# A change to a kernel

A Trainium2 kernel in Tile. Each change is traced through the code before it is run; then its result is given, and at the end why.

## The inputs

From the reference program:

~~~python
D_MODEL = 2048
BATCH = 1
SEQ = 1024
DEPTH = 1
NSA_HEADS = 16
NSA_GROUPS = 4
NSA_HEAD_DIM = 64
NSA_REP = NSA_HEADS // NSA_GROUPS
NSA_WIDTH = NSA_HEADS * NSA_HEAD_DIM
KV_WIDTH = NSA_GROUPS * NSA_HEAD_DIM
CMP_BLOCK = 32
CMP_STRIDE = 16
CMP_HIDDEN = 128
SEL_BLOCK = 64
SEL_TOPK = 8
WINDOW = 512
Q_BLOCK = 128
SSM_WIDTH = 1024
SSM_GROUP = 16
SSM_GROUPS = SSM_WIDTH // SSM_GROUP
SSM_STATE = 64
DT_MIN = 1e-3
DT_MAX = 1e-1
REL_BUCKETS = 32
REL_MAX_DIST = 128
DEEPNORM_ALPHA = (2 * DEPTH) ** 0.25
DEEPNORM_BETA = (8 * DEPTH) ** -0.25
LN_EPS = 1e-5
MASK_VALUE = -1e30
FORCE_VALUE = 1e4
IN_SPLITS = (NSA_WIDTH, 6 * KV_WIDTH, 3 * NSA_HEADS, NSA_WIDTH, SSM_WIDTH, SSM_WIDTH, D_MODEL, D_MODEL)
IN_WIDTH = sum(IN_SPLITS)
kernel_name = 'hybrid_nsa_s5_gated_block'
~~~

The reference program's inputs, by name, type and shape:

~~~text
x: float32 [1, 1024, 2048]
c: float32 [1, 2048]
w_ada: float32 [1, 2048, 6144]
b_ada: float32 [1, 6144]
w_in: float32 [1, 2048, 9776]
rel_bias: float32 [32, 16]
cmp_pos_k: float32 [1, 32, 64]
cmp_pos_v: float32 [1, 32, 64]
w_cmp_k1: float32 [1, 2048, 128]
w_cmp_k2: float32 [1, 128, 64]
w_cmp_v1: float32 [1, 2048, 128]
w_cmp_v2: float32 [1, 128, 64]
ssm_a_re: float32 [1, 64, 64]
ssm_a_im: float32 [1, 64, 64]
ssm_log_dt: float32 [1, 64]
ssm_b_re: float32 [1, 64, 64, 16]
ssm_b_im: float32 [1, 64, 64, 16]
ssm_c_re: float32 [1, 64, 16, 64]
ssm_c_im: float32 [1, 64, 16, 64]
ssm_d: float32 [1, 1024]
w_glu: float32 [1, 1024, 1024]
b_glu: float32 [1, 1024]
w_branch_nsa: float32 [1, 1024, 2048]
w_branch_ssm: float32 [1, 1024, 2048]
w_out: float32 [1, 2048, 2048]
ln_g: float32 [1, 2048]
ln_b: float32 [1, 2048]
~~~

## The kernel

This version passes the check below. Parts that the changes do not touch are left out, as marked.

~~~python
import math
from contextlib import ExitStack
import concourse.bass as bass
from concourse import mybir
F32 = mybir.dt.float32
F32R = mybir.dt.float32r
I32 = mybir.dt.int32
AF = mybir.ActivationFunctionType
ALU = mybir.AluOpType
AX = mybir.AxisListType
PSUM = bass.MemoryType.PSUM
DRAM = bass.MemoryType.DRAM
ADD, SUB, MUL, MAX, MIN = ALU.add, ALU.subtract, ALU.mult, ALU.max, ALU.min
D = 2048
T = 1024
KT = 16
H = 16
G = 4
NB = 8
ALPHA = 2.0 ** 0.25
EPS = 1e-5
NEG = 1e30
def hybrid_kernel(tc, A, out, dbg=None, stop=None):
    with ExitStack() as es:
        _hybrid(es, tc, A, out, dbg, stop)
def row_stats(nc, pool, st):
    V, S = nc.vector, nc.scalar
    mv = pool.tile([128, 2], F32, name="mv", tag="mv", bufs=2)
    V.bn_aggr(mv, st)
    v = pool.tile([128, 3], F32, name="rsd", tag="rsd", bufs=2)
    V.tensor_scalar(v[:, 0:1], mv[:, 1:2], EPS, None, op0=ADD)
    V.reciprocal(v[:, 1:2], v[:, 0:1])
    S.activation(v[:, 2:3], v[:, 1:2], AF.Sqrt)
    V.scalar_tensor_tensor(v[:, 1:2], v[:, 2:3], v[:, 2:3], v[:, 0:1], op0=MUL, op1=MUL)
    V.tensor_scalar(v[:, 1:2], v[:, 1:2], -0.5, 1.5, op0=MUL, op1=ADD)
    V.tensor_tensor(mv[:, 1:2], v[:, 2:3], v[:, 1:2], op=MUL)
    return mv
def _hybrid(es, tc, A, out, dbg, stop):
    nc = tc.nc
    V, S, P, PE = nc.vector, nc.scalar, nc.gpsimd, nc.tensor
    ld, st_ = nc.sync.dma_start, nc.gpsimd.dma_start
    rd = nc.gpsimd.dma_start
    def f(ap):
        return ap.bitcast(F32)
    dp = es.enter_context(tc.tile_pool(name="dram", bufs=1, space=DRAM))
    def scratch(name, shape):
        return dp.tile(shape, F32, name=name)
    us_d = [scratch(f"us_d{i}", [128, 8, 128]) for i in range(8)]
    y_d = [scratch(f"y_d{i}", [8, 16, 8, 128]) for i in range(8)]
    y2_d = [scratch(f"y2_d{i}", [128, T]) for i in range(8)]
    cin_d = [scratch(f"cin_d{i}", [128, 16, 64]) for i in range(4)]
    q_d = [scratch(f"q_d{i}", [4, 128, T]) for i in range(G)]
    k_d = [[scratch(f"k_d{w}_{g}", [2, 64, T]) for g in range(G)] for w in range(2)]
    v_d = [[[scratch(f"v_d{w}_{g}_{hf}", [128, 4, 128]) for hf in range(2)] for g in range(G)] for w in range(2)]
    za_d = [scratch(f"za_d{i}", [128, T]) for i in range(8)]
    zb_d = [scratch(f"zb_d{i}", [128, T]) for i in range(8)]
    ga_d = [scratch(f"ga_d{i}", [128, T]) for i in range(16)]
    gb_d = [scratch(f"gb_d{i}", [128, T]) for i in range(16)]
    gate_d = scratch("gate_d", [1, D])
    kcc_d = scratch("kcc_d", [2, 128, G, 64])
    vcc_d = scratch("vcc_d", [64, G, 128])
    tz_d = [scratch(f"tz_d{g}", [4, 128, 768]) for g in range(G)]
    ob_d = [[scratch(f"ob_d{hf}_{i}", [2, 128, 512]) for i in range(8)] for hf in range(2)]
    oa_d = [[scratch(f"oa_d{hf}_{g}", [2, 128, 2, 512]) for g in range(G)] for hf in range(2)]
    mb_d = [[scratch(f"mb_d{hf}_{i}", [128, 512]) for i in range(16)] for hf in range(2)]
    cst = es.enter_context(tc.tile_pool(name="cst", bufs=1))
    ident = cst.tile([128, 240], F32, name="ident")
    ld(ident, A["ident"])
    ones = cst.tile([128, 128], F32, name="ones")
    V.memset(ones, 1.0)
    cP = cst.tile([128, KT, 32], F32, name="cP")
    ld(cP, A["c"])
    bada = cst.tile([128, KT, 2], F32, name="bada")
    ld(bada, A["bada"])
    mods = cst.tile([128, KT, 2], F32, name="mods")
    gts = cst.tile([128, NB, 48], F32, name="gts")
    p1 = ExitStack()
    xh = p1.enter_context(tc.tile_pool(name="xh", bufs=32))
    wp = p1.enter_context(tc.tile_pool(name="wp", bufs=4))
    def w_unit(src):
        raw = wp.tile([128, 4, 128], F32, name="wraw", tag="wraw", bufs=2)
        ld(raw, src)
        hi = wp.tile([128, 4, 128], F32R, name="whi", tag="whi")
        S.copy(hi, raw)
        lo = wp.tile([128, 4, 128], F32R, name="wlo", tag="wlo")
        V.tensor_tensor(lo, raw, f(hi), op=SUB)
        return hi, lo
    hhi, hlo = [None] * KT, [None] * KT
    w_in = A["w_in"]
    def mm6(ps, k, hi, lo, ku):
        a = k == 0
        z = k == KT - 1
        for hf in range(2):
            c = slice(512 * hf, 512 * hf + 512)
            PE.matmul(ps[hf], hi[:, ku], hhi[k][:, c], start=a, stop=False)
            PE.matmul(ps[hf], hi[:, ku], hlo[k][:, c], start=False, stop=False)
        for hf in range(2):
            c = slice(512 * hf, 512 * hf + 512)
            PE.matmul(ps[hf], lo[:, ku], hhi[k][:, c], start=False, stop=z)
    stp = p1.enter_context(tc.tile_pool(name="st", bufs=3))
    def stage(dt=F32):
        return stp.tile([128, T], dt, name="stg", tag="stg")
    s0 = ExitStack()
    p0 = s0.enter_context(tc.tile_pool(name="p0", bufs=1))
    pp = s0.enter_context(tc.tile_pool(name="pp0", bufs=1, space=PSUM))
    xn = []
    for b in range(NB):
        t = xh.tile([128, T], F32, name=f"xa{b}", tag="xh"), xh.tile([128, T], F32, name=f"xb{b}", tag="xh")
        st6 = p0.tile([128, 4, 6], F32, name="st6", tag="st6", bufs=2)
# ... lines 110 to 114 left out
        for c in range(2):
            V.tensor_scalar(t[c], t[c], mv[:, 0:1], mv[:, 1:2], op0=SUB, op1=MUL)
        xn.append(t)
    xs = []
    for k in range(KT):
        t = (p0 if k == KT - 1 else xh).tile([128, T], F32, name=f"x{k}", tag="x15" if k == KT - 1 else "xh")
        for hf in range(2):
            tp = pp.tile([128, 512], F32, name="tp", tag="tp")
            for b in range(4):
                PE.transpose(tp[:, 128 * b:128 * b + 128], xn[4 * hf + b][k // 8][:, 128 * (k % 8):128 * (k % 8) + 128], ident[:, :128])
            S.copy(t[:, 512 * hf:512 * hf + 512], tp)
        xs.append(t)
    NS = 3
    acc = [[pp.tile([128, 512], F32, name="acc", tag="st", bufs=6) for _ in range(2)] for _ in range(NS)]
    units = [None] * NS
    for k in range(KT):
        mp = pp.tile([128, 512], F32, name="mp", tag="mp")
        for qd in range(4):
            wa = p0.tile([128, 4, 256], F32, name="wa", tag="wa", bufs=5)
            ld(wa, A["w_ss"][k][:, 4 * qd:4 * qd + 4])
            for kk in range(4):
                PE.matmul(mp[32 * kk:32 * kk + 32, :256], cP[:, 4 * qd + kk], wa[:, kk],
                          start=qd == 0, stop=qd == 3, tile_position=(0, 32 * kk))
        pm = p0.tile([128, 256], F32, name="pm", tag="pm", bufs=2)
        S.copy(pm, mp[:, :256])
        for i in range(2):
            PE.matmul(mp[:, 256 + i:257 + i], pm[:, 128 * i:128 * i + 128], ones[:, :1], start=True, stop=True)
        V.tensor_tensor(mods[:, k], mp[:, 256:258], bada[:, k], op=ADD)
        V.tensor_scalar(mods[:, k, 0:1], mods[:, k, 0:1], 1.0, None, op0=ADD)
        V.tensor_scalar(xs[k], xs[k], mods[:, k, 0:1], mods[:, k, 1:2], op0=MUL, op1=ADD)
        hhi[k] = xh.tile([128, T], F32R, name=f"hhi{k}", tag="xh")
        S.copy(hhi[k], xs[k])
        hlo[k] = xh.tile([128, T], F32R, name=f"hlo{k}", tag="xh")
        V.tensor_tensor(hlo[k], xs[k], f(hhi[k]), op=SUB)
        if k % 4 == 0:
            units = [w_unit(w_in[TILES["us"][i]][:, k:k + 4]) for i in range(NS)]
        for i in range(NS):
            mm6(acc[i], k, *units[i], k % 4)
    def ev_us(ps, i):
        s = stage()
        sv_ = s.rearrange("p (s m) -> p s m", s=8)
        for hf in range(2):
            S.copy(sv_[:, :, 64 * hf:64 * hf + 64], ps[hf].rearrange("p (m s) -> p s m", s=8))
        st_(us_d[i], sv_)
    for i in range(NS):
        ev_us(acc[i], i)
    s0.close()
    ps1 = p1.enter_context(tc.tile_pool(name="ps1", bufs=4, space=PSUM))
    pss_cm = tc.tile_pool(name="pss", bufs=4, space=PSUM)
    pss = pss_cm.__enter__()
    sc_cm = tc.tile_pool(name="sc", bufs=1)
    ssm = Ssm(nc, tc, A, sc_cm.__enter__(), ident, ld, rd, st_)
    def dense(wi, ev, *a):
        ps = [ps1.tile([128, 512], F32, name="dps", tag="d") for _ in range(2)]
        for u in range(4):
            hi, lo = w_unit(w_in[wi][:, 4 * u:4 * u + 4])
            for ku in range(4):
                mm6(ps, 4 * u + ku, hi, lo, ku)
        ev(ps, *a)
    def bank():
        return pss.tile([128, 512], F32, name="sps", tag="s")
    def ev_cin(ps, i):
        s = stage()
        v = s.rearrange("p (b m) -> p b m", b=16)
        for hf in range(2):
            S.copy(v[:, :, 32 * hf:32 * hf + 32], ps[hf].rearrange("p (m b) -> p b m", b=16))
        st_(cin_d[i], v)
    def ev_split(ps, scale):
        hi, lo = stage(F32R), stage(F32R)
        for hf in range(2):
            c = slice(512 * hf, 512 * hf + 512)
            S.mul(hi[:, c], ps[hf], scale)
            V.scalar_tensor_tensor(lo[:, c], ps[hf], scale, f(hi[:, c]), op0=MUL, op1=SUB)
        return f(hi), f(lo)
    def ev_q(ps, i):
        hi, lo = ev_split(ps, -0.125)
        for j in range(2):
            h = 2 * i + j
            st_(q_d[h // 4][h % 4, 0:64], hi[64 * j:64 * j + 64])
            st_(q_d[h // 4][h % 4, 64:128], lo[64 * j:64 * j + 64])
    def ev_k(ps, w, i):
        hi, lo = ev_split(ps, 1.0)
        for j in range(2):
            st_(k_d[w][2 * i + j][0], hi[64 * j:64 * j + 64])
            st_(k_d[w][2 * i + j][1], lo[64 * j:64 * j + 64])
    def ev_v(ps, w, i):
        s = stage()
        for hf in range(2):
            S.copy(s[:, 512 * hf:512 * hf + 512], ps[hf])
        for hf in range(2):
            tp = bank()
            for b in range(4):
                PE.transpose(tp[:, 128 * b:128 * b + 128], s[:, 512 * hf + 128 * b:512 * hf + 128 * b + 128], ident[:, :128])
            vt = stp.tile([128, 2, 4, 128], F32R, name="vt", tag="stg")
            tv = tp.rearrange("p (b g d) -> p g b d", b=4, g=2)
            S.copy(vt[:, :, :, 0:64], tv)
            V.tensor_tensor(vt[:, :, :, 64:128], tv, f(vt[:, :, :, 0:64]), op=SUB)
            for j in range(2):
                st_(v_d[w][2 * i + j][hf], f(vt[:, j]))
    def ev_silu2(ps, dst):
        s = stage()
        for hf in range(2):
            c = slice(512 * hf, 512 * hf + 512)
            S.activation(s[:, c], ps[hf], AF.Tanh, scale=0.5)
            V.scalar_tensor_tensor(s[:, c], s[:, c], 1.0, ps[hf], op0=ADD, op1=MUL)
        st_(dst, s)
    def ev_tanh(ps, dst):
        s = stage()
        for hf in range(2):
            S.activation(s[:, 512 * hf:512 * hf + 512], ps[hf], AF.Tanh, scale=0.5)
        st_(dst, s)
    def dense_ng():
        ps = [ps1.tile([128, 512], F32, name="dps", tag="d") for _ in range(2)]
        for u in range(4):
            raw = wp.tile([128, 4, 64], F32, name="wng", tag="wraw", bufs=2)
            ld(raw, A["w_ng"][:, 4 * u:4 * u + 4])
            hl = wp.tile([128, 4, 128], F32R, name="whl", tag="whi")
            S.copy(hl[:, :, 0:64], raw)
            V.tensor_tensor(hl[:, :, 64:128], raw, f(hl[:, :, 0:64]), op=SUB)
            for ku in range(4):
                k = 4 * u + ku
                for hf in range(2):
                    c = slice(512 * hf, 512 * hf + 512)
                    PE.matmul(ps[hf], hl[:, ku], hhi[k][:, c], start=k == 0, stop=False)
                    PE.matmul(ps[hf], hl[:, ku], hlo[k][:, c], start=False, stop=k == KT - 1)
        s = stage()
        low = stp.tile([64, T], F32, name="low", tag="stg")
        for hf in range(2):
            c = slice(512 * hf, 512 * hf + 512)
            S.copy(low[:, c], ps[hf][64:128])
            V.tensor_tensor(s[0:64, c], ps[hf][0:64], low[:, c], op=ADD)
        tp = bank()
        for b in range(NB):
            PE.transpose(tp[:, 64 * b:64 * b + 64], s[0:64, 128 * b:128 * b + 128], ident[0:64, 0:64])
        S.activation(gts, tp.rearrange("p (b c) -> p b c", b=NB)[:, :, 0:48], AF.Tanh, scale=0.5)
        V.tensor_scalar(gts, gts, 0.5, 0.5, op0=MUL, op1=ADD)
    with tc.tile_pool(name="t5", bufs=1) as t5:
        rb = t5.tile([32, H], F32, name="rb")
        ld(rb, A["rel_bias"])
        oh = t5.tile([32, 768], F32, name="oh")
        ld(oh, A["onehot"])
        mk = t5.tile([H, 768], F32, name="mk")
        ld(mk, A["dist_mask"][0:1, :].to_broadcast([H, 768]))
        ln = t5.tile([H, 768], F32, name="ln")
        for a, z in ((0, 512), (512, 768)):
            tp = bank()
            PE.matmul(tp[0:H, 0:z - a], rb, oh[:, a:z], start=True, stop=True)
            V.tensor_tensor(ln[:, a:z], tp[0:H, 0:z - a], mk[:, a:z], op=ADD)
        for g in range(G):
            st_(tz_d[g], ln[4 * g:4 * g + 4].unsqueeze(1).to_broadcast([4, 128, 768]))
    def gate_part(c):
        cs = slice(512 * c, 512 * c + 512)
        gp = bank()
        for k in range(KT):
            wg = gpl.tile([128, 512], F32, name="wg", tag="wg", bufs=2)
            ld(wg, A["w_gate"][k][:, cs])
            r = 32 * (k % 4)
            PE.matmul(gp[r:r + 32], cP[:, k], wg, start=k < 4, stop=k >= 12, tile_position=(0, r))
        t = gpl.tile([128, 512], F32, name="gp", tag="gp")
        S.copy(t, gp)
        b = gpl.tile([32, 512], F32, name="gb", tag="gb")
        ld(b, A["b_gate"][0:1, cs].to_broadcast([32, 512]))
        g2 = bank()
        PE.matmul(g2[0:32], ones[:, 0:32], t, start=True, stop=True)
        V.tensor_tensor(b, b, g2[0:32], op=ADD)
        st_(gate_d[:, cs], b[0:1])
    jobs = []
    for i in range(NS, 8):
        jobs.append((TILES["us"][i], ev_us, i))
    for n, i in (("kc", 0), ("kc", 1), ("vc", 2), ("vc", 3)):
        jobs.append((TILES[n][i % 2], ev_cin, i))
    for i in range(8):
        jobs.append((TILES["q"][i], ev_q, i))
    for n, w in (("ks", 0), ("kw", 1)):
        for i in range(2):
            jobs.append((TILES[n][i], ev_k, w, i))
    for n, w in (("vs", 0), ("vw", 1)):
        for i in range(2):
            jobs.append((TILES[n][i], ev_v, w, i))
    n_first = len(jobs)
    for i in range(8):
        jobs.append((TILES["za"][i], ev_silu2, za_d[i]))
    for i in range(16):
        jobs.append((TILES["ga"][i], ev_tanh, ga_d[i]))
    for i in range(16):
        jobs.append((TILES["gb"][i], ev_tanh, gb_d[i]))
    for i in range(8):
        jobs.append((TILES["zb"][i], ev_silu2, zb_d[i]))
    sp_cm = tc.tile_pool(name="sp", bufs=1)
    sp = sp_cm.__enter__()
    n = 0
    for b in range(8):
        for _ in range(3 if b == 0 else 2):
            dense(*jobs[n])
            n += 1
        ssm.block(sp, bank, b, us_d[b], y_d[b], y2_d[b], stage)
    sp_cm.__exit__(None, None, None)
    sc_cm.__exit__(None, None, None)
    while n < n_first:
        dense(*jobs[n])
        n += 1
    dense_ng()
    with tc.tile_pool(name="cp", bufs=1) as cp:
        compress(nc, cp, A, bank, cin_d, kcc_d, vcc_d, ld, rd, st_)
        for _ in range(3):
            dense(*jobs[n])
            n += 1
    with tc.tile_pool(name="gpl", bufs=1) as gpl:
        for c in range(4):
            gate_part(c)
            dense(*jobs[n])
            n += 1
    pss_cm.__exit__(None, None, None)
    env = dict(nc=nc, A=A, ld=ld, rd=rd, st=st_, ident=ident, gts=gts, k_d=k_d, v_d=v_d, kcc_d=kcc_d,
               vcc_d=vcc_d, q_d=q_d, za_d=za_d, tz_d=tz_d, oa_d=oa_d)
    if not stop:
        with tc.tile_pool(name="at", bufs=1) as ap, tc.tile_pool(name="aps", bufs=1, space=PSUM) as aps:
            att = Attention(env, ap, aps, 0, dict(pw=2, psl=2, pt=2, s=2, t=1, o=1))
            n0, units = n, 0
            for g in range(G):
                att.group(g)
                for qb in range(4):
                    att.unit(qb)
                    units += 1
                    while n < len(jobs) and n - n0 < units * (len(jobs) - n0) // 16:
                        dense(*jobs[n])
                        n += 1
        while n < len(jobs):
            dense(*jobs[n])
            n += 1
    p1.close()
    w2p = es.enter_context(tc.tile_pool(name="w2p", bufs=4))
    opd = es.enter_context(tc.tile_pool(name="opd", bufs=18))
    evp = es.enter_context(tc.tile_pool(name="evp", bufs=2))
    hb = cst.tile([128, 8], F32, name="hb")
    ld(hb, A["b_glu"])
    V.tensor_scalar(hb, hb, 0.5, None, op0=MUL)
    def split(pool, src, shape, tag, bufs):
        hi = pool.tile(shape, F32R, name=tag + "h", tag=tag + "h", bufs=bufs)
        S.copy(hi, src)
        lo = pool.tile(shape, F32R, name=tag + "l", tag=tag + "l", bufs=bufs)
        V.tensor_tensor(lo, src, f(hi), op=SUB)
        return hi, lo
    def product(ps, w, x):
        for u in range(2):
            raw = w2p.tile([128, 4, 128], F32, name="w2raw", tag="w2raw", bufs=3)
            ld(raw, w[:, 4 * u:4 * u + 4])
            hi, lo = split(w2p, raw, [128, 4, 128], "w2", 3)
            for j in range(4):
                k = 4 * u + j
                PE.matmul(ps, hi[:, j], x[k][0], start=k == 0, stop=False)
                PE.matmul(ps, hi[:, j], x[k][1], start=False, stop=False)
                PE.matmul(ps, lo[:, j], x[k][0], start=False, stop=k == 7)
    def ev(name, dt=F32, pool=None):
        return (pool or evp).tile([128, 512], dt, name=name, tag=name, bufs=2)
    def fetch(name, src, by=rd):
        t = ev(name)
        by(t, src)
        return t
    def operand(srcs):
        x = []
        for hi_, lo_ in srcs:
            p = [opd.tile([128, 512], F32R, name="op", tag="op") for _ in range(2)]
            rd(f(p[0]), hi_)
            rd(f(p[1]), lo_)
            x.append(p)
        return x
    halves = [slice(0, 512), slice(512, 1024)]
    def glu(psum, hf, gp):
        x = []
        for k in range(8):
            t = fetch("y2", y2_d[k][:, halves[hf]])
            hi = opd.tile([128, 512], F32R, name="op", tag="op")
            S.copy(hi, t)
            lo = opd.tile([128, 512], F32R, name="op", tag="op")
            V.tensor_tensor(lo, t, f(hi), op=SUB)
            x.append((hi, lo))
        for i in range(8):
            ps = psum()
            product(ps, A["w_glu"][i], x)
            y2 = fetch("y2", y2_d[i][:, halves[hf]])
            zb = fetch("ga", zb_d[i][:, halves[hf]])
            t = ev("t", pool=gp)
            S.activation(t, ps, AF.Tanh, bias=hb[:, i:i + 1], scale=0.5)
            V.scalar_tensor_tensor(t, t, 1.0, y2, op0=ADD, op1=MUL)
            V.tensor_tensor(t, t, zb, op=MUL)
            hi, lo = ev("hi", F32R, gp), ev("lo", F32R, gp)
            S.mul(hi, t, 0.25)
            V.scalar_tensor_tensor(lo, t, 0.25, f(hi), op0=MUL, op1=SUB)
            st_(ob_d[hf][i][0], f(hi))
            st_(ob_d[hf][i][1], f(lo))
            yield
    def branch_ssm(psum, hf):
        x = operand([(ob_d[hf][k][0], ob_d[hf][k][1]) for k in range(8)])
        for i in range(16):
            ps = psum()
            product(ps, A["w_bs"][i], x)
            gb = fetch("ga", gb_d[i][:, halves[hf]])
            V.scalar_tensor_tensor(gb, gb, 1.0, ps, op0=ADD, op1=MUL)
            st_(mb_d[hf][i], gb)
            yield
    def branch_nsa(psum, hf, mp):
        x = operand([(oa_d[hf][k // 2][0, :, k % 2], oa_d[hf][k // 2][1, :, k % 2]) for k in range(8)])
        m = []
        for i in range(16):
            ps = psum()
            product(ps, A["w_bn"][i], x)
            ga = fetch("ga", ga_d[i][:, halves[hf]])
            mb = fetch("y2", mb_d[hf][i])
            V.scalar_tensor_tensor(ga, ga, 1.0, ps, op0=ADD, op1=MUL)
            V.tensor_tensor(ga, ga, mb, op=ADD)
            hi = mp.tile([128, 512], F32R, name="m", tag="m")
            lo = mp.tile([128, 512], F32R, name="m", tag="m")
            S.mul(hi, ga, 0.5)
            V.scalar_tensor_tensor(lo, ga, 0.5, f(hi), op0=MUL, op1=SUB)
            m.append((hi, lo))
        return m
    with tc.tile_pool(name="at2", bufs=1) as ap, tc.tile_pool(name="aps2", bufs=1, space=PSUM) as aps:
        def psum_d():
            return aps.tile([128, 512], F32, name="d2", tag="d2", bufs=2)
        att = Attention(env, ap, aps, 1, dict(pw=8, psl=4, pt=3, s=3, t=2, o=1, q=2, pc=2, ot=2, k=2))
        def work():
            for hf in range(2):
                yield from glu(psum_d, hf, ap)
            for hf in range(2):
                yield from branch_ssm(psum_d, hf)
        w, n, units = work(), 0, 0
        for g in range(G):
            att.group(g)
            for qb in range(4, 8):
                att.unit(qb)
                units += 1
                while n < units * 48 // 16:
                    next(w)
                    n += 1
        for _ in w:
            pass
    mp = es.enter_context(tc.tile_pool(name="mp", bufs=32))
    tl = es.enter_context(tc.tile_pool(name="tl", bufs=1))
    ps3 = es.enter_context(tc.tile_pool(name="ps3", bufs=8, space=PSUM))
    def psum_e():
        return ps3.tile([128, 512], F32, name="e", tag="e")
    rows = {}
    for n in ("ln_g", "ln_b"):
        rows[n] = tl.tile([128, D], F32, name=n)
        ld(rows[n], A[n][0:1, :].to_broadcast([128, D]))
    gate = tl.tile([128, D], F32, name="gate")
    rd(gate, gate_d[0:1, :].to_broadcast([128, D]))
    def out_tokens(m, hf):
        r = [tl.tile([128, D], F32, name="r", tag="r", bufs=5) for _ in range(4)]
        stt = [tl.tile([128, 4, 6], F32, name="stt", tag="stt", bufs=5) for _ in range(4)]
        for c in range(4):
            cs = slice(512 * c, 512 * c + 512)
            acc = [psum_e() for _ in range(4)]
            for k in range(KT):
                raw = w2p.tile([128, 512], F32, name="wo", tag="w2raw", bufs=3)
                ld(raw, A["w_out"][k][:, cs])
                hi, lo = split(w2p, raw, [128, 512], "w2", 3)
                for b in range(4):
                    t = slice(128 * b, 128 * b + 128)
                    PE.matmul(acc[b], m[k][0][:, t], hi, start=k == 0, stop=False)
                    PE.matmul(acc[b], m[k][0][:, t], lo, start=False, stop=False)
                    PE.matmul(acc[b], m[k][1][:, t], hi, start=False, stop=k == KT - 1)
            for b in range(4):
                x = fetch("y2", A["x"][512 * hf + 128 * b:512 * hf + 128 * b + 128, cs], ld)
                V.tensor_tensor(r[b][:, cs], acc[b], gate[:, cs], op=MUL)
                V.scalar_tensor_tensor(r[b][:, cs], x, ALPHA, r[b][:, cs], op0=MUL, op1=ADD)
                V.bn_stats(stt[b][:, c], r[b][:, cs])
        for b in range(4):
            mv = row_stats(nc, tl, stt[b])
            nm = tl.tile([128, 1], F32, name="nm", tag="nm", bufs=2)
            V.tensor_scalar(nm, mv[:, 0:1], mv[:, 1:2], -1.0, op0=MUL, op1=MUL)
            for c in range(2):
                cs = slice(T * c, T * c + T)
                S.activation(r[b][:, cs], r[b][:, cs], AF.Identity, bias=nm, scale=mv[:, 1:2])
                V.tensor_tensor(r[b][:, cs], r[b][:, cs], rows["ln_g"][:, cs], op=MUL)
                (P if c else V).tensor_tensor(r[b][:, cs], r[b][:, cs], rows["ln_b"][:, cs], op=ADD)
                ld(out[512 * hf + 128 * b:512 * hf + 128 * b + 128, cs], r[b][:, cs])
    for hf in range(2):
        m = branch_nsa(psum_e, hf, mp)
        out_tokens(m, hf)
    if dbg:
        lists = dict(us=us_d, y=y_d, y2=y2_d, cin=cin_d, q=q_d, k=k_d[0] + k_d[1],
                     v=[x for w in range(2) for g in range(G) for x in v_d[w][g]], za=za_d, zb=zb_d, ga=ga_d, gb=gb_d,
                     kcc=[kcc_d], vcc=[vcc_d], tz=tz_d, oa=oa_d[0] + oa_d[1], ob=ob_d[0] + ob_d[1], mb=mb_d[0] + mb_d[1])
        for n, o in dbg.items():
            if n in lists:
                for i, t in enumerate(lists[n][:o.shape[0]]):
                    ld(o[i], t)
        if "gt" in dbg:
            ld(dbg["gt"], gts)
def compress(nc, cp, A, bank, cin_d, kcc_d, vcc_d, ld, rd, st_):
    V, S, PE = nc.vector, nc.scalar, nc.tensor
    NC = 63
    def f(ap):
        return ap.bitcast(F32)
    def split(name, src, shape):
        hi = cp.tile(shape, F32R, name=name + "h", tag=name + "h")
        lo = cp.tile(shape, F32R, name=name + "l", tag=name + "l")
        S.copy(hi, src)
        V.tensor_tensor(lo, src, f(hi), op=SUB)
        return hi, lo
    for kind in range(2):
        n = "kv"[kind]
        raw = cp.tile([128, 8, G, 66], F32, name="craw", tag="craw")
        V.memset(raw[:, :, :, 64:66], 0.0)
        for par in range(2):
            for g in range(G):
                rd(raw[64 * par:64 * par + 64, :, g, 0:64], cin_d[2 * kind + g // 2][64 * (g % 2):64 * (g % 2) + 64, par::2])
        t = split("ct", raw, [128, 8, G, 66])
        pos = cp.tile([128, 16], F32, name="cpos", tag="cpos")
        ld(pos, A["pos_" + n])
        hid = bank()
        pb = bank()
        for u in range(4):
            w = cp.tile([128, 4, 128], F32, name="cw1", tag="cw1")
            ld(w, A[f"w_{n}1"][:, 4 * u:4 * u + 4])
            wh, wl = split("cw", w, [128, 4, 128])
            for j in range(4):
                i = 4 * u + j
# ... lines 535 to 540 left out
        b = cp.tile([128, 1], F32, name="cb", tag="cb")
        S.copy(b, pb[:, 0:1])
        u_ = cp.tile([128, 256], F32, name="cu", tag="cu")
        V.tensor_scalar(u_, hid[:, :256], b, None, op0=ADD)
        z = cp.tile([128, 256], F32, name="cz", tag="cz")
        V.tensor_tensor(z, u_, u_, op=MUL)
        V.tensor_scalar(z, z, 0.044715, 1.0, op0=MUL, op1=ADD)
        V.tensor_tensor(z, z, u_, op=MUL)
        S.activation(z, z, AF.Tanh, scale=math.sqrt(2 / math.pi))
        V.tensor_scalar(u_, u_, 0.5, None, op0=MUL)
        hd = cp.tile([128, G, 64], F32, name="chd", tag="chd")
# ... lines 552 to 554 left out
        if kind == 0:
            w2 = cp.tile([128, 128], F32, name="cw2", tag="cw2")
            ld(w2, A["w_k2"])
            w2h, w2l = split("cw2", w2, [128, 128])
            hh, hl = split("chs", hd, [128, G, 64])
            o = bank()
            ov = o[:, :256]
            hh, hl = (x.rearrange("p g n -> p (g n)") for x in (hh, hl))
            PE.matmul(ov, w2h, hh, start=True, stop=False)
            PE.matmul(ov, w2h, hl, start=False, stop=False)
            PE.matmul(ov, w2l, hh, start=False, stop=True)
            for i, x in enumerate(split("cko", ov, [128, 256])):
                st_(kcc_d[i], f(x).rearrange("p (g n) -> p g n", g=G))
        else:
            w2 = cp.tile([128, 64], F32, name="cw2v", tag="cw2v")
            ld(w2, A["w_v2"])
            o = bank()
            for g in range(G):
                PE.matmul(o[0:64, 64 * g:64 * g + 64], hd[:, g], w2, start=True, stop=True)
            vo = cp.tile([64, G, 128], F32R, name="cvo")
            ov = o[0:64, :256].rearrange("p (g d) -> p g d", g=G)
            S.copy(vo[:, :, 0:64], ov)
            V.tensor_tensor(vo[:, :, 64:128], ov, f(vo[:, :, 0:64]), op=SUB)
            st_(vcc_d, f(vo))
class Attention:
    def __init__(self, env, pool, pspool, half, bufs):
        self.__dict__.update(env)
        self.pool, self.pspool, self.half, self.bufs = pool, pspool, half, bufs
        self.NK = 512 * (half + 1)
        self.fb = 1 + half
        self.BW0 = 0 if half else 128
        if half:
            self.selc = pool.tile([128, 4, 2, 16], F32, name="selc")
            self.ld(self.selc, self.A["sel_const"])
        else:
            self.rowm = pool.tile([128, 1], F32, name="rowm")
            self.ld(self.rowm, self.A["row_mask"])
        self.zero = pool.tile([128, 16], F32, name="zero16")
        self.nc.vector.memset(self.zero, 0.0)
    def tl(self, name, shape, dt=F32, kind=None, n=1):
        return self.pool.tile(shape, dt, name=name, tag=name, bufs=self.bufs.get(kind, n) if kind else n)
    def psum(self, tag):
        return self.pspool.tile([128, 512], F32, name="p" + tag, tag="p" + tag, bufs=self.bufs[tag])
    def group(self, g):
        V, rd, NK, half = self.nc.vector, self.rd, self.NK, self.half
        self.g = g
        def f(ap):
            return ap.bitcast(F32)
        self.KS, self.KW = [], []
        WW = 64 + NK + 64 * half
        for i in range(2):
            ks = self.tl(f"ks{i}", [128, NK], F32R, "k")
            kw = self.tl(f"kw{i}", [128, WW], F32R, "k")
            for r in range(2):
                rows = slice(64 * r, 64 * r + 64)
                rd(f(ks)[rows], self.k_d[0][g][i][:, :NK])
                rd(f(kw)[rows, 64:64 + NK], self.k_d[1][g][i][:, :NK])
            rd(f(kw)[:, 0:64], self.kcc_d[i, :, g])
            if half:
                rd(f(kw)[:, 64 + NK:], self.kcc_d[i, :, g])
            self.KS.append(ks)
            self.KW.append(kw)
        nb = NK // 128
        self.VS = self.tl("vs", [128, nb, 128], F32R, "kv")
        self.VW = self.tl("vw", [128, nb, 128], F32R, "kv")
        for hf in range(half + 1):
            rd(f(self.VS)[:, 4 * hf:4 * hf + 4], self.v_d[0][g][hf])
            rd(f(self.VW)[:, 4 * hf:4 * hf + 4], self.v_d[1][g][hf])
        self.VC = self.tl("vc", [64, 128], F32R, "kv")
        rd(f(self.VC), self.vcc_d[:, g])
        w = 640 - self.BW0
        self.BW = self.tl("bw", [128, 4, w], F32, "kv")
        t = self.tz_d[g]
        rd(self.BW, bass.AP(tensor=t.tensor, offset=t.offset + 127 + self.BW0, ap=[[767, 128], [768 * 128, 4], [1, w]]))
        self.BC = self.tl("bc", [128, 4, 120], F32, "kv")
        V.memset(self.BC[:, :, 0:48], 0.0)
        V.memset(self.BC[:, :, 63:120], NEG)
        V.tensor_copy(self.BC[:, :, 48:63], self.BW[:, :, 415 - self.BW0:640 - self.BW0:16])
    def scores(self, q, h, K, total, c0):
        PE = self.nc.tensor
        nch = -(-total // 512)
        base = -(-(total // nch) // 64) * 64
        out = []
        for c in range(nch):
            a, z = base * c, min(total, base * (c + 1))
            ps = self.psum("s")
            for i in range(2):
                PE.matmul(ps[:, :z - a], q[:, h], K[i][:, c0 + a:c0 + z], start=i == 0, stop=i == 1)
            out.append((a, z, ps))
        return out
    def unit(self, qb):
        nc, g, half = self.nc, self.g, self.half
        V, S, PE, P = nc.vector, nc.scalar, nc.tensor, nc.gpsimd
        rd, st_ = self.rd, self.st
        def f(ap):
            return ap.bitcast(F32)
# ... lines 651 to 659 left out
        ns = 128 * (qb + 1)
        nwi = 640 if half else 512
        npr = 1 if half else 2
        def reduce(slot, h, steps):
            for i, (p, b, o) in enumerate(steps):
                V.tensor_tensor_reduce(out=o, in0=p, in1=b, scale=1.0, scalar=3e38 if i == 0 else mn[:, h, slot + i - 1:slot + i],
                                       op0=ADD, op1=MIN, accum_out=mn[:, h, slot + i:slot + i + 1])
            return mn[:, h, slot + len(steps) - 1:slot + len(steps)]
# ... lines 668 to 671 left out
        O = self.psum("o")
        def compressed_and_window(h):
            w = pw[h] = self.tl("pw", [128, nwi], F32, "pw")
            cmp0 = 0 if qb <= 5 else 64 + self.NK
            key0 = 64 + 128 * max(0, qb - 4)
            lo = min(cmp0, key0)
            total = max(cmp0 + 64, key0 + nw) - lo
            sw = []
            for a, z, ps in self.scores(q, h, self.KW, total, lo):
# ... lines 681 to 685 left out
                if x < y:
                    b0 = 640 - nw - self.BW0 + x - key0
                    sw.append((ps[:, x - a:y - a], self.BW[:, h, b0:b0 + y - x], w[:, x - key0:y - key0]))
            m = reduce(1, h, sw)
            S.activation(w[:, :nw], w[:, :nw], AF.Exp, bias=m, scale=-1.0, accum_out=sums[:, h, 2:3])
        def select():
# ... lines 692 to 708 left out
            P.tensor_tensor(near.rearrange("p h (j k) -> p h j k", k=64),
                            self.BW[:, :, 384:640].rearrange("p h (j k) -> p h j k", k=64),
                            msk[:, 2 * qb - 2:2 * qb + 2].unsqueeze(1).unsqueeze(3).to_broadcast([128, 4, 4, 64]), op=ADD)
            return msk, near
        def selected(h):
            s = pS[h] = self.tl("psl", [128, self.NK], F32, "psl")
            steps = []
            for a, z, ps in self.scores(q, h, self.KS, ns, 0):
                y = min(z, far)
                if a < y:
                    k = (y - a) // 64
                    steps.append((ps[:, :y - a].rearrange("p (j k) -> p j k", k=64),
                                  msk[:, a // 64:y // 64].unsqueeze(2).to_broadcast([128, k, 64]),
                                  s[:, a:y].rearrange("p (j k) -> p j k", k=64)))
                x = max(a, far)
                if x < z:
                    if near is not None:
                        b = near[:, h, x - far:z - far]
                    else:
                        b0 = 640 - ns + x - self.BW0
                        b = self.BW[:, h, b0:b0 + z - x]
                    steps.append((ps[:, x - a:z - a], b, s[:, x:z]))
            m = reduce(4, h, steps)
            S.activation(s[:, :ns], s[:, :ns], AF.Exp, bias=m, scale=-1.0, accum_out=sums[:, h, 1:2])
        def flip(srcs, n):
            tp = self.psum("t")
            for i, x in enumerate(srcs):
                PE.transpose(tp[0:n, 128 * i:128 * i + 128], x, self.ident[:, :128])
            w = 128 * len(srcs)
            hi = self.tl("pth", [128, 256 * self.fb], F32R, "pt")
            lo = self.tl("ptl", [128, 256 * self.fb], F32R, "pt")
            S.copy(hi[0:n, :w], tp[0:n, :w])
            V.tensor_tensor(lo[0:n, :w], tp[0:n, :w], f(hi[0:n, :w]), op=SUB)
            return hi, lo
# ... lines 743 to 780 left out
        V.scalar_tensor_tensor(t, t, 0.5, za, op0=MUL, op1=MUL)
        hi = self.tl("oh", [128, 2, 128], F32R, "ot")
        lo = self.tl("ol", [128, 2, 128], F32R, "ot")
        S.copy(hi, t)
        V.tensor_tensor(lo, t, f(hi), op=SUB)
# ... lines 786 to 788 left out
def _tiles():
    t, o = {}, 0
    for n, c in (("q", 8), ("kc", 2), ("vc", 2), ("ks", 2), ("vs", 2), ("kw", 2), ("vw", 2),
                 ("za", 8), ("us", 8), ("zb", 8), ("ga", 16), ("gb", 16)):
        t[n] = list(range(o, o + c))
        o += c
    return t
TILES = _tiles()
class Ssm:
    def __init__(self, nc, tc, A, sc, ident, ld, rd, st_):
        self.nc, self.tc, self.A, self.sc = nc, tc, A, sc
        self.ident, self.ld, self.rd, self.st_ = ident, ld, rd, st_
        with tc.tile_pool(name="sct", bufs=1) as tp:
            self.tables(tp)
    def tables(self, tp):
        nc, sc, A, ld = self.nc, self.sc, self.A, self.ld
        V, S = nc.vector, nc.scalar
        n_ = [0]
        def t():
            n_[0] += 1
            return tp.tile([128, 32], F32, name=f"ss{n_[0]}")
        def tt(a, b, op, o=None):
            o = t() if o is None else o
            V.tensor_tensor(o, a, b, op=op)
            return o
        def ts(a, s1, op0, s2=None, op1=None, o=None):
            o = t() if o is None else o
            if op1 is None:
                V.tensor_scalar(o, a, s1, None, op0=op0)
            else:
                V.tensor_scalar(o, a, s1, s2, op0=op0, op1=op1)
            return o
        def stt(a, s, b, op0, op1, o=None):
            o = t() if o is None else o
            V.scalar_tensor_tensor(o, a, s, b, op0=op0, op1=op1)
            return o
        def exp(x):
# ... lines 826 to 835 left out
            e = tp.tile([128, 32], I32, name=f"ssi{n_[0]}")
# ... lines 837 to 840 left out
        def cmul(o, a, b):
            tt(tt(a[0], b[0], MUL), tt(a[1], b[1], MUL), SUB, o[0])
            tt(tt(a[0], b[1], MUL), tt(a[1], b[0], MUL), ADD, o[1])
# ... lines 844 to 848 left out
        _, dt = exp(ldt)
# ... lines 850 to 866 left out
        PW = [sc.tile([128, 32, 9], F32, name=f"pw{i}") for i in range(2)]
        V.memset(PW[0][:, :, 0], 1.0)
        V.memset(PW[1][:, :, 0], 0.0)
        ts(nr, 1.0, ADD, o=PW[0][:, :, 1])
# ... lines 871 to 874 left out
        RV = [sc.tile([128, 32, 8], F32, name=f"rv{i}") for i in range(2)]
# ... lines 876 to 882 left out
        F = [sc.tile([128, 32], F32, name=f"f{i}") for i in range(2)]
        tt(tt(tt(nr, ar, MUL), tt(li, ai, MUL), ADD), rd, MUL, F[0])
        tt(tt(tt(li, ar, MUL), tt(nr, ai, MUL), SUB), rd, MUL, F[1])
        rho = sc.tile([128, 32], F32, name="rho")
# ... lines 887 to 889 left out
        UP = [sc.tile([128, 32, 7], F32, name=f"up{i}") for i in range(2)]
# ... lines 891 to 900 left out
        dm = sc.tile([128, 16], F32, name="dmask")
        ld(dm, A["dmask"])
        self.PW, self.RV, self.F, self.rho, self.UP, self.dm = PW, RV, F, rho, UP, dm
    def block(self, sp, bank, b, us_d, y_d, y2_d, stage):
        nc, A, ld, rd, st_, ident = self.nc, self.A, self.ld, self.rd, self.st_, self.ident
        V, S, PE = nc.vector, nc.scalar, nc.tensor
        al = slice(4 * b, 4 * b + 4)
        def tl(tag, shape):
            return sp.tile(shape, F32, name=tag, tag=tag)
        def tt(o, a, c, op):
            V.tensor_tensor(o, a, c, op=op)
        U = tl("U", [128, 8, 128])
        for s in range(8):
            rd(U[16 * s:16 * s + 16], us_d[:, s, :].rearrange("(g c) m -> c g m", g=8))
        B = [tl(f"B{i}", [128, 4, 16]) for i in range(2)]
        C = [tl(f"C{i}", [128, 4, 16]) for i in range(2)]
# ... lines 917 to 932 left out
        def mid(a):
            return a.unsqueeze(2).to_broadcast(full)
        def last(a):
            return a.unsqueeze(3).to_broadcast(full)
        RV = [last(self.RV[i][:, al]) for i in range(2)]
        PW = [last(self.PW[i][:, al, 1:9]) for i in range(2)]
        E = [tl(f"e{i}", full) for i in range(2)]
# ... lines 940 to 945 left out
        W = [tl(f"v{i}", full) for i in range(2)]
# ... lines 947 to 958 left out
        ET = [tl(f"et{i}", [128, 4, 128]) for i in range(2)]
# ... lines 960 to 972 left out
        for hf in range(2):
# ... lines 974 to 979 left out
        X = [bank(), bank()]
# ... lines 981 to 985 left out
        R = [tl(f"rot{i}", [128, 4, 128]) for i in range(2)]
# ... lines 987 to 1020 left out
        Y = [bank(), bank()]
# ... lines 1022 to 1039 left out
        V.tensor_scalar(z, z, 0.044715, 1.0, op0=MUL, op1=ADD)
        tt(z, z, y, MUL)
        S.activation(z, z, AF.Tanh, scale=math.sqrt(2 / math.pi))
# ... lines 1043 to 1114 left out
def kernel(**inputs):
# ... lines 1116 to 1120 left out
    aps = {k[3:]: nc.dram_tensor(k, v.shape, mybir.dt.from_np(v.dtype), kind="ExternalInput").ap()
           for k, v in arrays.items()}
    out = nc.dram_tensor("out_0", (T, D), F32, kind="ExternalOutput").ap()
# ... lines 1124 to 1128 left out
~~~

## The check

Each version is built for the chip and then run in the instruction-level simulator with its race detector on. The run must end, and the outputs must be finite and agree with the reference within bounds. A version can fail by a data race, a semaphore race, a deadlock, NaN or inf, wrong values, a read of memory that it has not written, or a refusal by the build. The simulator fills memory that was never written with NaN and refuses most reads of bytes that still belong to an earlier tile. Tile gives a tile its slot at its first write; tiles of one tag take their slots in the order in which the code first writes them, while other ready work may be reordered; a deadlock over slots is found when the kernel is built.

## Change 1, to the kernel above

~~~diff
--- before.py
+++ after.py
@@ -20,6 +20,7 @@
 ALPHA = 2.0 ** 0.25
 EPS = 1e-5
 NEG = 1e30
+WPRI = 300
 def hybrid_kernel(tc, A, out, dbg=None, stop=None):
     with ExitStack() as es:
         _hybrid(es, tc, A, out, dbg, stop)
@@ -57,6 +58,7 @@
     ga_d = [scratch(f"ga_d{i}", [128, T]) for i in range(16)]
     gb_d = [scratch(f"gb_d{i}", [128, T]) for i in range(16)]
     gate_d = scratch("gate_d", [1, D])
+    m_d = [scratch(f"m_d{i}", [128, 512]) for i in range(16)]
     kcc_d = scratch("kcc_d", [2, 128, G, 64])
     vcc_d = scratch("vcc_d", [64, G, 128])
     tz_d = [scratch(f"tz_d{g}", [4, 128, 768]) for g in range(G)]
@@ -164,12 +166,15 @@
     pss = pss_cm.__enter__()
     sc_cm = tc.tile_pool(name="sc", bufs=1)
     ssm = Ssm(nc, tc, A, sc_cm.__enter__(), ident, ld, rd, st_)
+    side = iter(())
     def dense(wi, ev, *a):
         ps = [ps1.tile([128, 512], F32, name="dps", tag="d") for _ in range(2)]
         for u in range(4):
-            hi, lo = w_unit(w_in[wi][:, 4 * u:4 * u + 4])
+            with tc.high_priority(offset=WPRI):
+                hi, lo = w_unit(w_in[wi][:, 4 * u:4 * u + 4])
             for ku in range(4):
                 mm6(ps, 4 * u + ku, hi, lo, ku)
+            next(side, None)
         ev(ps, *a)
     def bank():
         return pss.tile([128, 512], F32, name="sps", tag="s")
@@ -262,35 +267,37 @@
             V.tensor_tensor(ln[:, a:z], tp[0:H, 0:z - a], mk[:, a:z], op=ADD)
         for g in range(G):
             st_(tz_d[g], ln[4 * g:4 * g + 4].unsqueeze(1).to_broadcast([4, 128, 768]))
-    def gate_part(c):
-        cs = slice(512 * c, 512 * c + 512)
-        gp = bank()
-        for k in range(KT):
-            wg = gpl.tile([128, 512], F32, name="wg", tag="wg", bufs=2)
-            ld(wg, A["w_gate"][k][:, cs])
-            r = 32 * (k % 4)
-            PE.matmul(gp[r:r + 32], cP[:, k], wg, start=k < 4, stop=k >= 12, tile_position=(0, r))
-        t = gpl.tile([128, 512], F32, name="gp", tag="gp")
-        S.copy(t, gp)
-        b = gpl.tile([32, 512], F32, name="gb", tag="gb")
-        ld(b, A["b_gate"][0:1, cs].to_broadcast([32, 512]))
-        g2 = bank()
-        PE.matmul(g2[0:32], ones[:, 0:32], t, start=True, stop=True)
-        V.tensor_tensor(b, b, g2[0:32], op=ADD)
-        st_(gate_d[:, cs], b[0:1])
+    def gate_steps(gpl):
+        for c in range(4):
+            cs = slice(512 * c, 512 * c + 512)
+            gp = bank()
+            for k in range(KT):
+                wg = gpl.tile([128, 512], F32, name="wg", tag="wg", bufs=2)
+                ld(wg, A["w_gate"][k][:, cs])
+                r = 32 * (k % 4)
+                PE.matmul(gp[r:r + 32], cP[:, k], wg, start=k < 4, stop=k >= 12, tile_position=(0, r))
+                yield
+            t = stp.tile([128, 512], F32, name="gp", tag="stg")
+            S.copy(t, gp)
+            b = stp.tile([32, 512], F32, name="gb", tag="stg")
+            ld(b, A["b_gate"][0:1, cs].to_broadcast([32, 512]))
+            g2 = bank()
+            PE.matmul(g2[0:32], ones[:, 0:32], t, start=True, stop=True)
+            V.tensor_tensor(b, b, g2[0:32], op=ADD)
+            st_(gate_d[:, cs], b[0:1])
     jobs = []
     for i in range(NS, 8):
         jobs.append((TILES["us"][i], ev_us, i))
     for n, i in (("kc", 0), ("kc", 1), ("vc", 2), ("vc", 3)):
         jobs.append((TILES[n][i % 2], ev_cin, i))
-    for i in range(8):
-        jobs.append((TILES["q"][i], ev_q, i))
     for n, w in (("ks", 0), ("kw", 1)):
         for i in range(2):
             jobs.append((TILES[n][i], ev_k, w, i))
     for n, w in (("vs", 0), ("vw", 1)):
         for i in range(2):
             jobs.append((TILES[n][i], ev_v, w, i))
+    for i in range(8):
+        jobs.append((TILES["q"][i], ev_q, i))
     n_first = len(jobs)
     for i in range(8):
         jobs.append((TILES["za"][i], ev_silu2, za_d[i]))
@@ -302,12 +309,15 @@
         jobs.append((TILES["zb"][i], ev_silu2, zb_d[i]))
     sp_cm = tc.tile_pool(name="sp", bufs=1)
     sp = sp_cm.__enter__()
+    side = gate_steps(sp)
     n = 0
     for b in range(8):
         for _ in range(3 if b == 0 else 2):
             dense(*jobs[n])
             n += 1
         ssm.block(sp, bank, b, us_d[b], y_d[b], y2_d[b], stage)
+    for _ in side:
+        pass
     sp_cm.__exit__(None, None, None)
     sc_cm.__exit__(None, None, None)
     while n < n_first:
@@ -316,14 +326,6 @@
     dense_ng()
     with tc.tile_pool(name="cp", bufs=1) as cp:
         compress(nc, cp, A, bank, cin_d, kcc_d, vcc_d, ld, rd, st_)
-        for _ in range(3):
-            dense(*jobs[n])
-            n += 1
-    with tc.tile_pool(name="gpl", bufs=1) as gpl:
-        for c in range(4):
-            gate_part(c)
-            dense(*jobs[n])
-            n += 1
     pss_cm.__exit__(None, None, None)
     env = dict(nc=nc, A=A, ld=ld, rd=rd, st=st_, ident=ident, gts=gts, k_d=k_d, v_d=v_d, kcc_d=kcc_d,
                vcc_d=vcc_d, q_d=q_d, za_d=za_d, tz_d=tz_d, oa_d=oa_d)
@@ -332,6 +334,9 @@
             att = Attention(env, ap, aps, 0, dict(pw=2, psl=2, pt=2, s=2, t=1, o=1))
             n0, units = n, 0
             for g in range(G):
+                while n < n0 + 2 * (g + 1):
+                    dense(*jobs[n])
+                    n += 1
                 att.group(g)
                 for qb in range(4):
                     att.unit(qb)
@@ -357,9 +362,10 @@
         return hi, lo
     def product(ps, w, x):
         for u in range(2):
-            raw = w2p.tile([128, 4, 128], F32, name="w2raw", tag="w2raw", bufs=3)
-            ld(raw, w[:, 4 * u:4 * u + 4])
-            hi, lo = split(w2p, raw, [128, 4, 128], "w2", 3)
+            with tc.high_priority(offset=WPRI):
+                raw = w2p.tile([128, 4, 128], F32, name="w2raw", tag="w2raw", bufs=3)
+                ld(raw, w[:, 4 * u:4 * u + 4])
+                hi, lo = split(w2p, raw, [128, 4, 128], "w2", 3)
             for j in range(4):
                 k = 4 * u + j
                 PE.matmul(ps, hi[:, j], x[k][0], start=k == 0, stop=False)
@@ -413,9 +419,8 @@
             V.scalar_tensor_tensor(gb, gb, 1.0, ps, op0=ADD, op1=MUL)
             st_(mb_d[hf][i], gb)
             yield
-    def branch_nsa(psum, hf, mp):
+    def branch_nsa(psum, hf):
         x = operand([(oa_d[hf][k // 2][0, :, k % 2], oa_d[hf][k // 2][1, :, k % 2]) for k in range(8)])
-        m = []
         for i in range(16):
             ps = psum()
             product(ps, A["w_bn"][i], x)
@@ -423,10 +428,14 @@
             mb = fetch("y2", mb_d[hf][i])
             V.scalar_tensor_tensor(ga, ga, 1.0, ps, op0=ADD, op1=MUL)
             V.tensor_tensor(ga, ga, mb, op=ADD)
+            yield ga
+    def merged(mp, srcs):
+        m = []
+        for t in srcs:
             hi = mp.tile([128, 512], F32R, name="m", tag="m")
             lo = mp.tile([128, 512], F32R, name="m", tag="m")
-            S.mul(hi, ga, 0.5)
-            V.scalar_tensor_tensor(lo, ga, 0.5, f(hi), op0=MUL, op1=SUB)
+            S.mul(hi, t, 0.5)
+            V.scalar_tensor_tensor(lo, t, 0.5, f(hi), op0=MUL, op1=SUB)
             m.append((hi, lo))
         return m
     with tc.tile_pool(name="at2", bufs=1) as ap, tc.tile_pool(name="aps2", bufs=1, space=PSUM) as aps:
@@ -438,13 +447,16 @@
                 yield from glu(psum_d, hf, ap)
             for hf in range(2):
                 yield from branch_ssm(psum_d, hf)
+            for i, t in enumerate(branch_nsa(psum_d, 0)):
+                st_(m_d[i], t)
+                yield
         w, n, units = work(), 0, 0
         for g in range(G):
             att.group(g)
             for qb in range(4, 8):
                 att.unit(qb)
                 units += 1
-                while n < units * 48 // 16:
+                while n < units * 64 // 16:
                     next(w)
                     n += 1
         for _ in w:
@@ -491,7 +503,7 @@
                 (P if c else V).tensor_tensor(r[b][:, cs], r[b][:, cs], rows["ln_b"][:, cs], op=ADD)
                 ld(out[512 * hf + 128 * b:512 * hf + 128 * b + 128, cs], r[b][:, cs])
     for hf in range(2):
-        m = branch_nsa(psum_e, hf, mp)
+        m = merged(mp, branch_nsa(psum_e, 1) if hf else (fetch("ga", x) for x in m_d))
         out_tokens(m, hf)
     if dbg:
         lists = dict(us=us_d, y=y_d, y2=y2_d, cin=cin_d, q=q_d, k=k_d[0] + k_d[1],
~~~

### Trace

1. Hunks in the diff's order.
 - `WPRI = 300`, a Python constant.
 - `m_d`: 16 DRAM tiles [128, 512].
 - `dense`: `w_unit` goes under `tc.high_priority(offset=WPRI)` (tags wraw, whi, wlo), and `next(side, None)` follows each of the four units.
 - `gate_part` becomes the generator `gate_steps`: tag wg is now in the pool passed in, `gp`/`gb` move to tag stg, and banks come from tag s.
 - Jobs: q moves behind k and v.
 - `side = gate_steps(sp)`, drained before `sp` closes.
 - The three dense calls beside `compress` and the `gpl` block go.
 - Attention half 0: dense calls before each `att.group(g)`.
 - `product`: weight load and split under high priority.
 - `branch_nsa` yields `ga`; `merged` does the final split.
 - `work` gains 16 steps that store `m_d`; the quota is 64. The tail reads `m_d` for half 0.

2. `side` binding. `dense` reads `side` from the enclosing `_hybrid`. It is first `iter(())`, then `gate_steps(sp)`; the closure sees the later value. The first `dense` call comes after the second assignment. After exhaustion `next(side, None)` gives None, so the dense calls after `sp` closes emit no gate work.

3. Gate trip count. The SSM loop runs 3 + 7·2 = 17 dense calls, so 68 `next` calls. Each c yields 16 times, so calls 1 to 16 do c=0. Call 17 does the tail of c=0 and k=0 of c=1. Call 33 starts c=2, call 49 starts c=3, and call 65 runs the last tail and ends. Calls 66 to 68 return None. All `wg` tiles lie within `sp`'s life, and `for _ in side` has nothing left.

4. Does an interrupted accumulation in `gp` stay correct? `PE.matmul(gp[r:r + 32], cP[:, k], wg, start=k < 4, ...)` writes rows 0, 32, 64, 96 for k=0..3 with start. k=4..15 accumulate, three more per quadrant. The Trainium skill's PSUM page says a first matmul clears the bits of one bank in the quadrants written. The matmuls in between write `dps` banks or other `s` tiles, and each tile is its own bank, so no foreign clear reaches `gp`. All 128 rows are written before `S.copy(t, gp)`. Closed.

5. Can the long-lived `gp` starve tag s, which has 4 slots? After three jobs (12 calls) c=0 stands at k=11, so `gp` is live across `ssm.block` 0 and three slots remain. Printed lines show `X = [bank(), bank()]` and later `Y = [bank(), bank()]`. If all four were live together, `gp` plus four would be five. The release of `gp` needs `t` in tag stg, first written after any stg tile of block 0, so a cycle would then be possible. Between X and Y stands `R = [tl(f"rot{i}", ...)]`, SBUF tiles of X's shape. This fits X being drained first, but the lines that read X are left out, as are the other `bank()` uses of `block`. No printed line needs more than two at once. The point stays a residual risk, not a finding.

6. Other users of s inside the loop. The 17 jobs are now 5 us, 4 cin, 4 k, 4 v. `ev_v` takes one `tp` at a time, released by the S.copy and V subtract. Gate tail: `gp` is released by `S.copy(t, gp)`, `g2` needs one bank, then the next `gp` comes. At most two gate tiles overlap. With `gp` live and one `tp`, the demand fits in 4.

7. Tag stg, 3 slots. `t` is 2 KiB and `b` 2 KiB, both within the 4 KiB slot. The tail runs between units, never inside an `ev`, so code order never holds an `ev`'s tiles open around it. At the tail `t` and `b` take two slots; `g2` consumes `t`, and `st_(gate_d[:, cs], b[0:1])` releases `b`. An earlier `ev_v` needs `s`, `vt`, `vt`, all earlier in the tag's order and with no dependence on the gate. No cycle is seen.

8. Reordered jobs. `us` 3..7 are still jobs 0..4. Blocks 0 to 2 use NS-produced `us_d`. Block 3 comes after 9 jobs, so `us_d[3]` exists; block 7 reads `us_d[7]` from job 4. `compress` reads `cin_d`, jobs 5 to 8. q is jobs 17..24, run by `while n < n_first` before attention. All writers come first in code.

9. Does half 0 read `za_d` before it is written? n0 is now 25, the first za job. Before group g the loop brings n to at least n0 + 2(g+1): two za tiles before group 0, and the fill of 3 jobs per unit reaches 12 by the end of group 0. Four heads of 64 columns are two 128-row tiles per group. The indexing in `unit` is left out, but 2g and 2g+1 is the head layout that `q_d[h // 4]` with h = 2i + j also has. The 48 remaining jobs equal 16·3, so all are run. `ga_d`, `gb_d` and `zb_d` are complete before `p1.close()`.

10. PSUM. In the loop, ps1 4 + pss 4 = 8 banks. In attention half 0, pss is closed and 4 + (2+1+1) = 8. In at2, s 3 + t 2 + o 1 + d2 2 = 8. No growth.

11. SBUF. `wg` adds 2·2 KiB to `sp`, while `gp` and `gb` share stg. Printed sizes in the loop: xh 128 KiB, wp 20 KiB, st 12 KiB, cst about 5.3 KiB, sc about 6.6 KiB, near 172 of about 208 KiB. The printed `sp` tiles (U, B, C, e, v, et, rot) come to about 21 KiB if `full` has 512 elements. The rest of `block` is left out, so the total cannot be formed.

12. High priority and slots. Could an early weight copy occupy ACT and block the evacuation it waits on? First writes within whi, wlo and wraw keep code order, so the oldest unit always holds its slots, and its matmuls depend only on `hhi`, `hlo` and a `dps` pair. The evacuations that free `dps` need no weight slot. Priority changes which ready work goes first; it adds no edge. `whl` of `dense_ng` uses the same tags in code order. In `product` the w2 tags have 3 slots and two units per call, and the argument is the same.

13. `work` count. glu 16, branch_ssm 32, nsa 16 make 64 yields. Unit 1 draws 4, unit 8 reaches 32, unit 16 reaches 64; `next(w)` never raises, and the `for` ends the generator. `branch_nsa(psum_d, 0)` reads `oa_d[0]` from half 0, `ga_d` from the jobs and `mb_d[0]` from steps 17 to 32. All are earlier. The operand takes 16 of 18 op slots as earlier operands release.

14. `m_d`. `st_(m_d[i], t)` writes unscaled `ga`; all 16 are emitted before the tail. `(fetch("ga", x) for x in m_d)` reads them back lazily, one per `merged` trip, with 2 slots. `S.mul(hi, t, 0.5)` and the `lo` line give the former values. Half 1 takes the yielded `ga` directly. The 32 `m` slots hold 16 pairs. These are DRAM tiles, so Tile orders the store and the load by a semaphore, which the Trainium skill's DMA page requires for a DMA that reads what another wrote.

15. Weighing. Counts, writers and values close. The riskiest access is the `gp` bank kept open across `ssm.block`; printed lines show X and Y as pairs separated by SBUF `R`, with a free slot left under that reading. Next is the 4 KiB in `sp`. Neither is shown to fail, so the forecast is a pass.

Verdict before the run: it passes the check (chance of passing: 73 in 100).

### Result

The version passed the check.

## Why change 1 passed

A near version produced NaN or inf:

~~~text
NonfiniteError: za_d0_113 has 16384 nan elements, 100%
~~~

From that version to this one:

~~~diff
--- before.py
+++ after.py
@@ -335,4 +335,7 @@
             n0, units = n, 0
             for g in range(G):
+                while n < n0 + 2 * (g + 1):
+                    dense(*jobs[n])
+                    n += 1
                 att.group(g)
                 for qb in range(4):
~~~

The easiest place to break it is the read of `za_d` in half 0's attention. `unit` multiplies by `za` in `V.scalar_tensor_tensor(t, t, 0.5, za, op0=MUL, op1=MUL)`, and those scratch tiles are written only by the `ev_silu2` jobs. In the kernel before the change, three `dense` calls beside `compress` and four beside `gate_part` ran first. Seven za jobs were therefore emitted before group 0, and the eighth after its first unit. The change removes all seven calls, so attention starts at n0 = 25, the first za job.

The fill after each unit comes too late for that unit: it adds three jobs only once `att.unit(qb)` has been emitted. `while n < n0 + 2 * (g + 1):` emits two za jobs before `att.group(0)`. By group 1 the fill has reached 12 jobs, so the guard acts only at g = 0.

The near version lacks exactly these three lines. Its first unit reads a `za_d0` that no earlier instruction wrote. By the check's stated rule, unwritten memory is NaN, which gives `za_d0_113 has 16384 nan elements, 100%`. Tile can order a read only after a write traced before it. The exact slice read is left out; 16384 equals 128 × 128.

The trace in hindsight. Step 9 decided it: it found n0 at 25 and closed the read with the two za jobs emitted before group 0. The final weighing ranked the open `gp` bank and the 4 KiB in `sp` as the main risks, while the near run shows the za order was a place where the edit really failed. Steps 5 and 11 rested partly on the left-out lines of `block`, and step 9 on the left-out indexing in `unit`. The pass settles for the check that the four `s` slots cause no build deadlock, that the SBUF space fits, and that the za tiles read are written in time. Behaviour on a chip is not run.

To carry over. When filler jobs are moved or removed from before a consumer, recount which scratch tiles have been written at the consumer's first trip, since a fill loop placed after that trip cannot supply it.
